# A change to a kernel

A Trainium2 kernel in raw Bass. Each change is traced through the code before it is run; then its result is given, and at the end why.

## The inputs

From the reference program:

~~~python
D_MODEL = 2048
BATCH = 1
SEQ = 256
DEPTH = 2
DEC_BATCH = 8
DEC_SEQ = 4
PAST_LEN = 1024
PAGE_SIZE = 128
D_A = D_MODEL // 2
A_GROUPS = 8
A_CHUNK = 128
B_HEADS = 8
B_HEAD_DIM = (D_MODEL // 2) // B_HEADS
D_B = B_HEADS * B_HEAD_DIM
MOBA_BLOCK = 256
MOBA_TOPK = 3
Q_BLOCK = 128
D_C = D_MODEL
CONV_W = 31
N_AB = (DEPTH + 1) // 2
N_CONV = DEPTH // 2
EPS = 1e-6
NEG = -1e30
kernel_name = 'hybrid_chunkmlp_moba_conformer_decode_step'
_drawn_inputs = setup_inputs
def setup_inputs(seed: int = 0) -> dict:
    key = jax.random.key(seed)
    ks = jax.random.split(key, 32)
    f = jnp.float32
    n_pages = PAST_LEN // PAGE_SIZE
    n_phys = (DEC_BATCH * n_pages * 5) // 4
    nrm = lambda k, s, sc: jax.random.normal(k, s, f) * sc
    d_ab_in = 3 * D_A + 4 * D_B
    perm = jax.random.permutation(ks[5], n_phys)[:DEC_BATCH * n_pages]
    return {
        'x_prompt': nrm(ks[0], (BATCH, SEQ, D_MODEL), 1.0),
        'x_sample': nrm(ks[1], (DEC_BATCH, DEC_SEQ, D_MODEL), 1.0),
        'cache_b_k': nrm(ks[2], (N_AB, n_phys, PAGE_SIZE, B_HEADS, B_HEAD_DIM), 1.0),
        'cache_b_v': nrm(ks[3], (N_AB, n_phys, PAGE_SIZE, B_HEADS, B_HEAD_DIM), 1.0),
        'state_c_conv': nrm(ks[4], (N_CONV, DEC_BATCH, CONV_W - 1, D_C), 0.5),
        'page_table': perm.reshape(DEC_BATCH, n_pages).astype(jnp.int32),
        'c_prompt': nrm(ks[6], (BATCH, D_MODEL), 1.0),
        'c_sample': nrm(ks[7], (DEC_BATCH, D_MODEL), 1.0),
        'ada_w': nrm(ks[8], (DEPTH, D_MODEL, 3 * D_MODEL), 0.5 * D_MODEL ** -0.5),
        'ada_b': nrm(ks[9], (DEPTH, 3 * D_MODEL), 0.01),
        'norm_g': 1.0 + nrm(ks[10], (DEPTH, D_MODEL), 0.05),
        'ab_w_in': nrm(ks[11], (N_AB, D_MODEL, d_ab_in), D_MODEL ** -0.5),
        'a_ln_g': 1.0 + nrm(ks[12], (N_AB, D_A), 0.05),
        'a_ln_b': nrm(ks[13], (N_AB, D_A), 0.05),
        'a_ws': nrm(ks[14], (N_AB, A_GROUPS, A_CHUNK, A_CHUNK), A_CHUNK ** -0.5),
        'a_bs': 1.0 + nrm(ks[15], (N_AB, A_GROUPS, A_CHUNK), 0.1),
        'ab_w_out': nrm(ks[16], (N_AB, D_A + D_B, D_MODEL), (D_A + D_B) ** -0.5),
        'c_w_in': nrm(ks[17], (N_CONV, D_MODEL, 3 * D_C), D_MODEL ** -0.5),
        'c_conv_w': nrm(ks[18], (N_CONV, CONV_W, D_C), CONV_W ** -0.5),
        'c_conv_b': nrm(ks[19], (N_CONV, D_C), 0.01),
        'c_ln_g': 1.0 + nrm(ks[20], (N_CONV, D_C), 0.05),
        'c_ln_b': nrm(ks[21], (N_CONV, D_C), 0.05),
        'c_w_out': nrm(ks[22], (N_CONV, D_C, D_MODEL), D_C ** -0.5),
        'final_norm_g': 1.0 + nrm(ks[23], (D_MODEL,), 0.05),
    }
def setup_inputs(seed=0):
    import zlib
    import numpy as np
    out = dict(_drawn_inputs(seed))
    spreads = {}
    factors = {'ada_b': 3.653, 'a_bs': 5.728, 'c_conv_b': 8.0, 'c_ln_g': 8.0, 'c_ln_b': 8.0}
    for name, (base, spread) in spreads.items():
        noise = np.random.default_rng([zlib.crc32(name.encode()), seed]).standard_normal(out[name].shape)
        drawn = base * np.exp(spread * noise) if base else spread * noise
        out[name] = __import__('jax').numpy.asarray(drawn.astype(out[name].dtype))
    for name, factor in factors.items():
        out[name] = (out[name] * factor).astype(out[name].dtype)
    return out
~~~

## The kernel

This version passes the check below. Parts that the changes do not touch are left out, as marked.

~~~python
from contextlib import ExitStack
import concourse.bass as bass
from concourse import mybir
F32 = mybir.dt.float32
F32R = mybir.dt.float32r
I32 = mybir.dt.int32
ACT = mybir.ActivationFunctionType
ALU = mybir.AluOpType
AX = mybir.AxisListType
P = 128
D = 2048
KC = D // P
SEQ = 256
NS, DS = 8, 4
SR0 = SEQ
R = SEQ + NS * DS
HEADS, HD = 8, 128
DA = 1024
GC = DA // P
# ... lines 20 to 24 left out
HALO = CW - 1
NC9 = 1 + NS
EPS = 1e-6
# ... lines 28 to 30 left out
PAIRS_QKV, PAIRS_REST, PAIRS_OUT, PAIRS_AB, PAIRS_Z = 12, 16, 8, 16, 8
P_QKV = 0
P_REST = P_QKV + PAIRS_QKV
P_OUT0 = P_REST + PAIRS_REST
P_AB = P_OUT0 + PAIRS_OUT
P_Z = P_AB + PAIRS_AB
P_OUT1 = P_Z + PAIRS_Z
X_QKV = 8
X_K = X_QKV + 6
X_REST = X_K + 8
X_OUT0 = X_REST + 12
X_AB = X_OUT0 + 2
A_QKV, A_REST, A_OUT0, A_AB = 8, 14, 18, 20
TAPROWS = 72
EXPOS = HALO + DS
def trunk(nc, x_prompt, x_sample, cache_k, cache_v, state_conv, page_table, c_prompt, c_sample, ada_w, ada_b,
# ... lines 47 to 65 left out
    with ExitStack() as ctx:
        def sb(name, shape, dt=F32):
            return ctx.enter_context(nc.sbuf_tensor(name, shape, dt))
        def sem(name):
            return ctx.enter_context(nc.semaphore(name))
        XT = sb("XT", [P, KC, R])
        HH = sb("HH", [P, KC, R], F32R)
        HL = sb("HL", [P, KC, R], F32R)
        NACT = 56 * R
        ACTS = sb("ACTS", [P, NACT])
        WRAW = sb("WRAW", [P, 4, 4, 256])
        WHI = sb("WHI", [P, 4, 4, 256], F32R)
        WLO = sb("WLO", [P, 4, 4, 256], F32R)
        XR = sb("XR", [P, 4, 2048])
        CT = sb("CT", [P, KC, 32])
        ADA = sb("ADA", [P, 48, NC9])
        VT = sb("VT", [P, 208])
        IDENT = sb("IDENT", [P, P])
# ... lines 84 to 89 stand in the diff
        RB = SCR[:, 0:R]
        SQ = [SCR[:, R:2 * R], SCR[:, 2 * R:3 * R]]
        ADAS = SCR[:, R:R + 512]
        PTAB = SCR[0:1, R + 512:R + 576].bitcast(I32)
        RZ = SCR[:, 0:2]
# ... lines 95 to 97 left out
        V_FIN = VT[:, 96:112]
        V_ADAB = VT[:, 112:208]
        def A(lo, n, parts=P):
            return ACTS[0:parts, lo:lo + n]
        def chunks(first, n):
            return A(first * R, n * R).rearrange("p (c r) -> p c r", r=R)
        Q, K, V = chunks(0, 8), chunks(8, 8), chunks(16, 8)
# ... lines 105 to 109 left out
        HOFF = KC * (SEQ + HALO + NS * EXPOS)
        HF = A(HOFF, KC * R).rearrange("p (c r) -> p c r", r=R)
        o = 24 * R
        KROW = [A(o, DA), A(o + 1024, DA), A(o + 2048, DA, 32)]
        VROW = [A(o + 3072, DA), A(o + 4096, DA)]
        PMASK = A(o + 5120, 384)
        PP = [A(o + 5504, 384), A(o + 5888, 384)]
        PPT = [A(o + 6272, 384), A(o + 6656, 384)]
# ... lines 118 to 145 left out
        GP = SEQ + HALO + NS * EXPOS
        GLU = A(0, KC * GP).rearrange("p (c n) -> p c n", n=GP)
        Y = HF
        STROW = [A(HOFF, D, 120), A(HOFF + D, D, 120)]
        EX = A(HOFF + KC * R, EXPOS * TAPROWS).rearrange("p (o l) -> p o l", l=TAPROWS)
        Z = XR[:].rearrange("p a n -> p (a n)")[:, 0:KC * R].rearrange("p (c r) -> p c r", r=R)
        YROW = [A(HOFF, D), A(HOFF + D, D), A(HOFF + 2 * D, D, 32)]
# ... lines 153 to 156 left out
        s_ident = sem("identity_built")
# ... lines 158 to 160 left out
        s_pmx, s_kv, s_res, s_res2, ada_part = (sem("pa_max"), sem("kv_stored"), sem("residual_added"),
# ... lines 162 to 165 left out
        cl_rdy, ln_mean, ln_y, ln_r, ln_s, ln_z, f_cpa, f_cpd, s_fin = (sem(n) for n in (
# ... lines 167 to 169 left out
        w_hi, w_lo, w_used = sem("w_hi"), sem("w_lo"), sem("w_used")
        acc_free = sem("acc_free")
        x_rdy = [sem(f"x_rdy{c}") for c in range(4)]
        x_used = sem("x_used")
        ada_cp, ada_tr, ada_done = sem("ada_copied"), sem("ada_turned"), sem("ada_done")
        s_sq, s_sqmm = sem("squares_ready"), sem("squares_summed")
        s_hf, s_hh, s_hl = sem("rows_normalised"), sem("input_hi"), sem("input_lo")
        s_act, s_dve, s_pool = sem("act_chain"), sem("dve_chain"), sem("pool_chain")
        s_stat, s_root = sem("statistic_ready"), sem("root_ready")
# ... lines 179 to 190 left out
        pts_rdy = sem("probs_staged")
        o_row, o_tr, o_cp = sem("o_row"), sem("o_turned"), sem("o_copied")
        g_ws, g_wst, g_wsc, g_act, g_vt, g_mix, g_bs = (sem("ws_masked"), sem("ws_turned"), sem("ws_copied"),
            sem("gate_acts"), sem("va_turned"), sem("mixed"), sem("bs_loaded"))
        st_ld, st_tr, st_cp = sem("state_loaded"), sem("state_turned"), sem("state_copied")
# ... lines 196 to 201 stand in the diff
        OUTS = [0]
        chain_n = {"act": 0, "dve": 0, "pool": 0}
        chain_sem = {"act": s_act, "dve": s_dve, "pool": s_pool}
        def link(eng, who, ins):
            chain_n[who] += 1
            ins.then_inc(chain_sem[who], 1)
            eng.wait_ge(chain_sem[who], chain_n[who])
        def bc(ap, shape):
            return ap.to_broadcast(shape)
        def part(ap):
            return ap.rearrange("p c (s i) -> p c s i", i=DS)
        def store(eng, dst, src):
            eng.dma_start(dst, src).then_inc(s_out, 16)
            OUTS[0] += 1
        def load_w(sp, p, c, w_v, col, first=False, turn=0):
# ... lines 217 to 220 left out
        def load_pair(sp, p, w_v, col, first=False, turn=0):
            for c in range(4):
                load_w(sp, p, c, w_v, col, first, turn)
        def split_hi(act, p, c, first=False):
            act.wait_ge(w_raw[c], 16 * p + 16)
            if not first:
                act.wait_ge(w_used, 4 * (p - 1) + c + 1)
            act.activation(WHI[:, c], WRAW[:, c], ACT.Copy).then_inc(w_hi, 1)
        def split_lo(eng, p, c):
            eng.wait_ge(w_hi, 4 * p + c + 1)
            eng.tensor_tensor(WLO[:, c], WRAW[:, c], WHI[:, c].bitcast(F32), ALU.subtract).then_inc(w_lo, 1)
        def split_hi4(act, p, first=False):
            for c in range(4):
                split_hi(act, p, c, first)
        def split_lo4(eng, p):
            for c in range(4):
                split_lo(eng, p, c)
        def products(pe, p, parity, inputs, first=False, turn=0):
            if not first:
                pe.wait_ge(acc_free, p - 1)
            for c in range(4):
                pe.wait_ge(w_lo, 4 * p + c + 1)
                pe.wait_ge(s_hl, inputs + 4 * c + 4)
                for kk in range(4):
                    k = 4 * ((c + turn) % 4) + kk
                    for n in range(2):
                        out = PS[:, ACC[2 * parity + n], 0:R]
                        whi, wlo = WHI[:, c, kk, n * P:(n + 1) * P], WLO[:, c, kk, n * P:(n + 1) * P]
                        s, e = c == 0 and kk == 0, c == 3 and kk == 3
                        pe.matmul(out, whi, HH[:, k, :], start=s, stop=False)
                        pe.matmul(out, whi, HL[:, k, :], start=False, stop=False)
                        last = pe.matmul(out, wlo, HH[:, k, :], start=False, stop=e)
                last.then_inc(w_used, 1)
        def copy_out(dve, p, parity, n):
            dve.wait_ge(w_used, 4 * p + 4)
            dst = A(n * R, 2 * R) if isinstance(n, int) else ACTS[:, bass.ds(n * R, 2 * R)]
            dve.tensor_copy(dst.rearrange("p (c r) -> p c r", r=R),
                            PS[:, 2 * parity:2 * parity + 2, 0:R]).then_inc(acc_free, 1)
        def add_gated(dve, p, parity, n, seq):
            dve.wait_ge(w_used, 4 * p + 4)
# ... lines 261 to 278 stand in the diff
                    sp.wait_ge(x_used, 4 * (quad - 1) + c + 1)
                for half in range(2):
                    k = 4 * c + 2 * half
                    sp.dma_start(XR[:, c, half * 1024:(half + 1) * 1024].rearrange("p (k n) -> p k n", k=2),
                                 ada_v[layer, :, k:k + 2, bass.ds(col, 512)]).then_inc(x_rdy[c], 16)
# ... lines 284 to 292 left out
        def ada_copy(act, quad, a, first=False):
            act.wait_ge(x_used, 4 * quad + 4)
            if not first:
                act.wait_ge(ada_tr, a)
            act.activation(ADAS, PS[:, M0, :], ACT.Copy).then_inc(ada_cp, 1)
        def ada_turn(pe, a, first=False):
# ... lines 299 to 303 left out
            last.then_inc(ada_tr, 1)
        def ada_reduce(dve, a, b, layer):
            dve.wait_ge(ada_tr, a + 1)
            dst = ADA[:, bass.ds(4 * b, 4), :]
            src = PS[:, M1, :].rearrange("p (m j r) -> p m r j", m=4, j=4)[:, :, 0:NC9, :]
            dve.tensor_reduce(dst, src, AX.X, ALU.add).then_inc(ada_part, 1)
            dve.wait_ge(ada_part, a + 1)
            bias = V_ADAB[:, bass.ds(48 * layer + 4 * b, 4)]
            dve.tensor_tensor(dst, dst, bc(bias.unsqueeze(2), [P, 4, NC9]), ALU.add).then_inc(ada_done, 1)
        def scale_times_gain(dve, layer):
            sc = ADA[:, 16:32, :]
            link(dve, "dve", dve.tensor_scalar(sc, sc, 1.0, None, ALU.add))
            link(dve, "dve", dve.tensor_tensor(sc, sc, bc(V_NORM[:, 16 * layer:16 * layer + 16].unsqueeze(2), [P, 16, NC9]), ALU.mult))
        def squares(act, src, n, base):
            for k in range(n):
                if base + k >= 2:
                    act.wait_ge(s_sqmm, base + k - 1)
                act.activation(SQ[k % 2], src[:, k, :], ACT.Square).then_inc(s_sq, 1)
        def sum_squares(pe, n, base, bank):
            for k in range(n):
                pe.wait_ge(s_sq, base + k + 1)
                pe.matmul(PS[:, bank, 0:R], ONES[:], SQ[k % 2], start=k == 0, stop=k == n - 1).then_inc(s_sqmm, 1)
        def variance_inverse(dve, base, bank, width, stat):
            dve.wait_ge(s_sqmm, base)
            link(dve, "dve", dve.tensor_scalar(RB, PS[:, bank, 0:R], 1.0 / width, EPS, ALU.mult, ALU.add))
            dve.reciprocal(RB, RB).then_inc(s_stat, 1)
        def root(act, n):
            act.wait_ge(s_stat, n)
            act.activation(RB, RB, ACT.Sqrt).then_inc(s_root, 1)
        def normalise(dve, n, base):
            dve.wait_ge(s_root, n)
            xs, hs = part(XT[:, :, SR0:R]), part(HF[:, :, SR0:R])
            link(dve, "dve", dve.tensor_tensor(HF[:, :, SR0:R], XT[:, :, SR0:R],
                                               bc(RB[:, SR0:R].unsqueeze(1), [P, KC, NS * DS]), ALU.mult))
            link(dve, "dve", dve.tensor_tensor(hs, hs, bc(ADA[:, 16:32, 1:NC9].unsqueeze(3), [P, KC, NS, DS]), ALU.mult))
            link(dve, "dve", dve.tensor_tensor(hs, hs, bc(ADA[:, 0:16, 1:NC9].unsqueeze(3), [P, KC, NS, DS]), ALU.add))
            for k in range(KC + 2):
                if k < KC:
                    dve.tensor_tensor(HF[:, k, 0:SEQ], XT[:, k, 0:SEQ], RB[:, 0:SEQ], ALU.mult).then_inc(s_hf, 1)
                if k >= 2:
                    lo_part(dve, HF, k - 2, k - 2, base + k - 2)
        def lo_part(dve, src, k, dst, count):
            dve.wait_ge(s_hh, count + 1)
            dve.tensor_tensor(HL[:, dst, :], src[:, k, :], HH[:, dst, :].bitcast(F32), ALU.subtract).then_inc(s_hl, 1)
        def modulate(act, hf_base, used):
            if used:
                act.wait_ge(w_used, used)
            for k in range(KC):
                act.wait_ge(s_hf, hf_base + k + 1)
                link(act, "act", act.activation(HF[:, k, 0:SEQ], HF[:, k, 0:SEQ], ACT.Identity,
                                                bias=ADA[:, k, 0:1], scale=ADA[:, 16 + k, 0:1]))
                act.activation(HH[:, k, :], HF[:, k, :], ACT.Copy).then_inc(s_hh, 1)
        def start_act(act):
            act.wait_ge(s_cz, 1)
            act.dma_start(CROW[0:1, :], c_prompt).then_inc(s_crow, 16)
            act.dma_start(CROW[1:NC9, :], c_sample).then_inc(s_crow, 16)
# ... lines 360 to 363 left out
            for t, rows in ((norm_g.rearrange("l (k p) -> (l k) p", p=P), 32),
# ... lines 365 to 370 left out
                act.dma_start(VROWS1[at:at + rows, :], t).then_inc(s_vec, 16)
# ... lines 372 to 379 left out
            with act.Fori(4, 6) as a:
                ada_copy(act, a, a)
            act.wait_ge(ada_tr, 6)
            act.wait_ge(s_setup_cp, 4 + KC)
            squares(act, XT, KC, 0)
            act.wait_ge(s_sqmm, KC)
            act.dma_start(PTAB, page_table.rearrange("(a s) t -> a (s t)", a=1)).then_inc(s_ptab, 16)
            with act.Fori(6, 8) as a:
                ada_copy(act, a, a)
            root(act, 1)
# ... lines 390 to 396 stand in the diff
            last.then_inc(s_setup_pe, 1)
            pe.wait_ge(s_vec, 9 * 16)
            pe.transpose(PS[:, M2, 0:112], VROWS1, IDENT[0:112, 0:112])
            pe.transpose(PS[:, M2, 112:208], VROWS2, IDENT[0:96, 0:96]).then_inc(s_setup_pe, 1)
            pe.wait_ge(s_setup_cp, 1)
            for k in range(KC):
                last = pe.transpose(PS[:, M3, k * CW:(k + 1) * CW], CWROW[:, k * P:(k + 1) * P], IDENT[0:CW, 0:CW])
            last.then_inc(s_setup_pe, 1)
            pe.wait_ge(s_consts, 1)
            pe.transpose(PS[:, ACC[3], 0:P], ROWSEED, IDENT[:]).then_inc(s_setup_pe, 1)
# ... lines 407 to 428 left out
        def start_dve(dve):
            dve.wait_ge(s_setup_pe, 1)
            dve.tensor_copy(CT[:], PS[:, M3, :].rearrange("p (k c) -> p k c", c=32)).then_inc(s_setup_cp, 1)
            dve.wait_ge(s_setup_pe, 2)
            dve.tensor_copy(VT[:], PS[:, M2, 0:208]).then_inc(s_setup_cp, 1)
            dve.wait_ge(s_setup_pe, 3)
            dve.tensor_copy(CWT[:], PS[:, M3, 0:KC * CW].rearrange("p (k c) -> p k c", c=CW)).then_inc(s_setup_cp, 1)
# ... lines 436 to 449 left out
            for k in range(KC):
                dve.wait_ge(s_setup_pe, 5 + k)
                dve.tensor_copy(XT[:, k, :], PS[:, ACC[k % 4], 0:R]).then_inc(s_setup_cp, 1)
            with dve.Fori(4, 6) as a:
                ada_reduce(dve, a, a, 0)
            variance_inverse(dve, KC, M3, D, 1)
            with dve.Fori(6, 8) as a:
                ada_reduce(dve, a, a, 0)
            dve.wait_ge(ada_done, 8)
            scale_times_gain(dve, 0)
            split_lo4(dve, 0)
            normalise(dve, 1, 0)
        def start_pool(pool):
            pool.memset(CROW, 0.0).then_inc(s_cz, 1)
            link(pool, "pool", pool.memset(IDENT[:], 0.0))
# ... lines 465 to 470 stand in the diff
                      allow_small_or_imprecise_dtypes=True)
            for h in range(HEADS):
                last = pool.memset(seed[32:33, :, h, :], SLOPES[h])
            link(pool, "pool", last)
            pool.sem_inc(s_consts, 1)
            pool.iota(BIAS, [[1, PAST]], base=-PAST, channel_multiplier=0, allow_small_or_imprecise_dtypes=True)
            pool.iota(IOTA4, [[0, NS], [1, DS]], base=0, channel_multiplier=0, allow_small_or_imprecise_dtypes=True)
            link(pool, "pool", pool.memset(OMASK, 0.0))
# ... lines 479 to 483 left out
            pool.sem_inc(s_consts, 1)
# ... lines 485 to 509 left out
        def qkv_dve(dve):
# ... lines 511 to 520 left out
            dve.wait_ge(acc_free, 12)
            dve.tensor_scalar(Q, Q, QSCALE, None, ALU.mult).then_inc(s_qs, 1)
        ROW_FILLS = ([(K, rt, half) for rt in range(3) for half in range(2)]
                     + [(V, rt, half) for rt in range(2) for half in range(2)])
        def rows_pe(pe):
            pe.wait_ge(acc_free, 12)
            for f, (t, rt, half) in enumerate(ROW_FILLS):
                if f >= 4:
                    pe.wait_ge((s_rowc, s_rowc2)[f % 2], (f - 4) // 2 + 1)
                rows = P if rt < 2 else NS * DS
# ... lines 531 to 538 left out
        def row_copy(eng, f):
            t, rt, half = ROW_FILLS[f]
            rows = P if rt < 2 else NS * DS
            dst = (KROW if f < 6 else VROW)[rt][:, half * 512:(half + 1) * 512]
# ... lines 543 to 563 left out
        def prompt_pe(pe):
# ... lines 565 to 568 left out
            for h in range(HEADS + 2):
                if h < HEADS:
                    if h >= 2:
                        pe.wait_ge(s_pb, h - 1)
                    bank = ACC[h % 2]
# ... lines 574 to 584 left out
                if 0 <= g < HEADS:
# ... lines 586 to 588 left out
                    bank, pt = (M2, M3)[g % 2], PPT[g % 2]
# ... lines 590 to 686 left out
        def kphase_act(act):
# ... lines 688 to 692 left out
            for b in range(2):
                with act.Fori(0, 4) as tp:
                    for j in range(4):
                        for hh in (0, 2):
                            dst = kt_wait(act, 4 * b + tp, j, hh)
# ... lines 698 to 705 left out
        def kphase_dve(dve):
# ... lines 707 to 722 left out
            for b in range(2):
                with dve.Fori(0, 4) as tp:
                    q = 4 * b + tp
                    for j in range(4):
                        for hh in (1, 3):
                            dst = kt_wait(dve, q, j, hh)
# ... lines 729 to 811 left out
        def o_place(dve, b):
            dve.wait_ge(o_tr, b + 1)
            for h in range(HEADS):
                src = PS[:, M2 + h // 4, (h % 4) * P:(h % 4 + 1) * P].rearrange("p (j g q) -> p j g q", j=4, g=HEADS)[:, :, h, :]
                dst = Q[:, h, SR0 + 16 * b:SR0 + 16 * b + 16].rearrange("p (j q) -> p j q", j=4)
# ... lines 817 to 847 left out
        MIXS = A(24 * R + 2048, 256).rearrange("p (g s t) -> p g s t", g=GC, s=NS)
        MIXT = A(16 * R + 2048, 256).rearrange("p (g s t) -> p g s t", g=GC, s=NS)
# ... lines 850 to 915 left out
        def gmlp_dve(dve):
            dve.wait_ge(g_mean, 1)
            link(dve, "dve", dve.tensor_scalar(RB, PS[:, M0, 0:R], 1.0 / DA, None, ALU.mult))
            dve.tensor_tensor(VA, VA, bc(RB.unsqueeze(1), [P, GC, R]), ALU.subtract).then_inc(g_ln, 1)
            dve.wait_ge(g_act, 3)
            dve.wait_ge(o_cp, 2)
            dve.tensor_tensor(Q, Q, ZB, ALU.mult).then_inc(g_yb, 1)
# ... lines 923 to 925 left out
            dve.wait_ge(s_root, 2)
            link(dve, "dve", dve.tensor_tensor(VA, VA, bc(RB.unsqueeze(1), [P, GC, R]), ALU.mult))
            for k in range(GC):
                dve.tensor_scalar(VA[:, k, :], VA[:, k, :], V_ALNG[:, k:k + 1], V_ALNB[:, k:k + 1], ALU.mult, ALU.add).then_inc(g_vn, 1)
            dve.wait_ge(g_wst, 1)
            dve.tensor_copy(WST, PS[:, M2:M3 + 1, :].rearrange("p a (g t) -> p (a g) t", t=P)).then_inc(g_wsc, 1)
            for x in range(2):
                dve.wait_ge(g_vt, 2 * x + 2)
                dve.tensor_copy(VAROW[:, x, 512:1024], PS[:, ACC[2 * x + 1], :]).then_inc(g_vcd, 1)
            dve.wait_ge(g_vt, 5)
            dve.tensor_copy(AVROW[:, 512:1024], PS[0:NS * DS, M3, :]).then_inc(g_av, 1)
# ... lines 937 to 940 left out
            for s in range(DS):
                n = DS - s
                w = W4.rearrange("p (g t s) -> p g t s", g=GC, t=DS)[:, :, s:, s].unsqueeze(2)
                dst = MIXS if s == 0 else MIXT
# ... lines 945 to 958 left out
            dve.tensor_tensor(VA, VA, ZA, ALU.mult).then_inc(g_ya, 1)
            for k in range(GC):
                lo_part(dve, VA, k, k, KC + GC + k)
        def out0_pe(pe):
            pe.wait_ge(g_mr, GC)
            with pe.Fori(0, 2) as i:
                p = P_OUT0 + 4 * i
                ada_sum_block(pe, X_OUT0 + i, A_OUT0 + i)
                products(pe, p, 0, KC, turn=2)
                products(pe, p + 1, 1, KC, turn=2)
# ... lines 969 to 995 stand in the diff
            pool.wait_ge(s_kv, 16 * 6)
            pool.memset(GLU[:, :, 0:HALO], 0.0).then_inc(s_zero, 1)
            for t in range(2):
                pool.dma_start(STROW[t], state_conv[0, 4 * t:4 * t + 4].rearrange("s w d -> (s w) d")).then_inc(st_ld, 16)
            store(pool, conv_sample[0, :, 0:HALO - DS, :], state_conv[0, :, DS:HALO, :])
        def state_pe(pe):
            pe.wait_ge(st_ld, 32)
            for f in range(8):
                t, g = f // 4, f % 4
                bank = (M2, M3)[f % 2]
                if f >= 2:
                    pe.wait_ge(st_cp, f - 1)
                for x in range(4):
                    last = pe.transpose(PS[:, bank, x * 120:(x + 1) * 120], STROW[t][:, (4 * g + x) * P:(4 * g + x + 1) * P],
                                        IDENT[0:120, 0:120])
                last.then_inc(st_tr, 1)
        def state_act(act):
            for f in range(8):
                t, g = f // 4, f % 4
                act.wait_ge(st_tr, f + 1)
                dst = GLU[:, 4 * g:4 * g + 4, SEQ + HALO:GP].rearrange("p c (s o) -> p c s o", o=EXPOS)
# ... lines 1017 to 1034 stand in the diff
            dve.tensor_copy(GLU[:, bass.ds(m, 2), HALO:HALO + SEQ], PS[:, 0:2, 0:SEQ])
            dst = GLU[:, bass.ds(m, 2), SEQ + HALO:GP].rearrange("p c (s o) -> p c s o", o=EXPOS)[:, :, :, HALO:EXPOS]
            dve.tensor_copy(dst, part(PS[:, 0:2, SR0:R])).then_inc(acc_free, 1)
        def glu_gate(dve, d):
            m = 2 * d
            dve.wait_ge(acc_free, P_AB + 2 * d + 2)
            sig = Y[:, bass.ds(m, 2), :]
            g = GLU[:, bass.ds(m, 2), HALO:HALO + SEQ]
            dve.tensor_tensor(g, g, sig[:, :, 0:SEQ], ALU.mult)
            g = GLU[:, bass.ds(m, 2), SEQ + HALO:GP].rearrange("p c (s o) -> p c s o", o=EXPOS)[:, :, :, HALO:EXPOS]
            dve.tensor_tensor(g, g, part(sig[:, :, SR0:R]), ALU.mult).then_inc(s_glu, 1)
        def sigmoid_b(act, d):
            act.wait_ge(w_used, 4 * (P_AB + 2 * d + 1) + 4)
            act.wait_ge(acc_free, P_AB + 2 * d + 1)
            act.activation(Y[:, bass.ds(2 * d, 2), :], PS[:, 2:4, 0:R], ACT.Sigmoid).then_inc(acc_free, 1)
        def spread(act, m, piece, first=False):
# ... lines 1051 to 1055 left out
            src = bass.AP(tensor=gp.tensor, offset=gp.offset, ap=[gp.ap[0], [1, hi - lo], [4, 64]])
            act.activation(EX[:, lo:hi, 0:64], src, ACT.Copy)
            srcs = g[:, SEQ + HALO:GP].rearrange("p (s o) -> p o s", o=EXPOS)[:, lo:hi, :]
            act.activation(EX[:, lo:hi, 64:TAPROWS], srcs, ACT.Copy).then_inc(s_ex, 1)
        TAPN = CW + 1
        def taps(dve, m, w0, w1):
            y = Y[:, bass.ds(m, 1), :].rearrange("p c r -> p (c r)")
            n0 = TAPN * m
            for w in range(w0, w1):
# ... lines 1065 to 1068 left out
                src = EX[:, w:w + DS, :].rearrange("p o l -> p (o l)")
                tap = CWT[:, bass.ds(m, 1), w:w + 1].rearrange("p a b -> p (a b)")
                dst = y if w % 2 == 0 else RB
# ... lines 1072 to 1077 left out
                else:
                    ins = dve.scalar_tensor_tensor(dst, src, tap, dst, ALU.mult, ALU.add)
                ins.then_inc(s_tap, 1)
            if w1 == CW:
                dve.wait_ge(s_tap, n0 + CW)
                dve.tensor_tensor(y, y, RB, ALU.add).then_inc(s_tap, 1)
# ... lines 1084 to 1095 left out
        def spread_part(act, m, p, s, last=False):
# ... lines 1097 to 1166 left out
        def z_act(act):
            for i in range(2):
                for s in range(4):
                    p = P_Z + 4 * i + s
                    act.wait_ge(w_used, 4 * p + 4)
                    n = 2 * (p - P_Z)
                    act.activation(Z[:, n:n + 2, :], PS[:, 2 * (s % 2):2 * (s % 2) + 2, 0:R], ACT.Silu).then_inc(acc_free, 1)
# ... lines 1174 to 1182 left out
        def cln_pool(pool):
            pool.wait_ge(s_tap, TAPN * KC)
            pool.tensor_copy(CL[:, :, 0:HALO], GLU[:, :, SEQ:SEQ + HALO])
            src = GLU[:, :, SEQ + HALO:GP].rearrange("p c (s o) -> p c s o", o=EXPOS)[:, :, :, HALO:EXPOS]
            pool.tensor_copy(CL[:, :, HALO:62].rearrange("p c (s i) -> p c s i", i=DS), src).then_inc(cl_rdy, 1)
        def cln_pe(pe):
            for k in range(KC):
                pe.wait_ge(s_tap, TAPN * (k + 1))
                last = pe.matmul(PS[:, M0, 0:R], ONES[:], Y[:, k, :], start=k == 0, stop=k == KC - 1)
            last.then_inc(ln_mean, 1)
            pe.wait_ge(cl_rdy, 1)
            pe.wait_ge(acc_free, P_OUT1)
# ... lines 1195 to 1208 stand in the diff
            for k in range(KC + 4):
                if k < KC:
                    dve.tensor_tensor(Y[:, k, :], Y[:, k, :], RB, ALU.mult).then_inc(ln_r, 1)
                if 2 <= k < KC + 2:
                    dve.wait_ge(ln_s, k - 1)
                    dve.tensor_tensor(YN[:, k - 2, :].rearrange("p (l i) -> p l i", i=DS),
                                      Y[:, k - 2, :].rearrange("p (i l) -> p l i", i=DS),
                                      Z[:, k - 2, :].rearrange("p (l i) -> p l i", i=DS), ALU.mult).then_inc(ln_z, 1)
# ... lines 1217 to 1223 stand in the diff
                    act.wait_ge(s_sqmm, base + k - 1)
                act.activation(SQ[k % 2], Y[:, k, :], ACT.Square).then_inc(s_sq, 1)
            root(act, 4)
            act.wait_ge(w_used, 4 * P_OUT1)
            for k in range(KC + 2):
                if k < KC:
                    act.wait_ge(ln_r, k + 1)
                    act.activation(Y[:, k, :], Y[:, k, :], ACT.Silu, bias=V_CLNB[:, k:k + 1], scale=V_CLNG[:, k:k + 1]).then_inc(ln_s, 1)
                if k >= 2:
                    act.wait_ge(ln_z, k - 1)
# ... lines 1234 to 1279 stand in the diff
            pool.wait_ge(cp_cp, 1)
            store(pool, conv_prompt[0, 0], CPROW[0:HALO])
            for s in range(NS):
                store(pool, conv_sample[0, s, HALO - DS:HALO, :], CPROW[HALO + DS * s:HALO + DS * s + DS])
        def rest_col(n):
            return 256 * (24 + n if n < 4 else n - 4)
        @block.sync
        def _(sp):
# ... lines 1288 to 1319 left out
            for i in range(8):
                load_pair(sp, P_OUT0 + i, wout_v, 256 * i, turn=2)
                if i in (1, 5):
                    load_ada(sp, X_OUT0 + 1 + i // 4, 1, 512 * (7 + i // 4))
            for i in range(4):
                for s in range(4):
                    d = 2 * i + s // 2
                    load_pair(sp, P_AB + 4 * i + s, cin_v, 256 * d + D * (s % 2))
                if i < 3:
                    load_ada(sp, X_AB + i + 1, 1, 512 * (9 + i))
            with sp.Fori(0, 8) as i:
# ... lines 1331 to 1344 stand in the diff
        def _(pe):
            start_pe(pe)
            qkv_pe(pe)
            rows_pe(pe)
            prompt_pe(pe)
            kphase_pe(pe)
            rest_pe(pe)
# ... lines 1352 to 1358 stand in the diff
            out1_pe(pe)
        @block.scalar
        def _(act):
            start_act(act)
# ... lines 1363 to 1424 left out
~~~

## The check

Each version is built for the chip and then run in the instruction-level simulator with its race detector on. The run must end, and the outputs must be finite and agree with the reference within bounds. A version can fail by a data race, a semaphore race, a deadlock, NaN or inf, wrong values, a read of memory that it has not written, or a refusal by the build. The simulator fills memory that was never written with NaN and refuses most reads of bytes that still belong to an earlier tile.

## Change 1, to the kernel above

~~~diff
--- before.py
+++ after.py
@@ -84,6 +84,7 @@
         ONES = sb("ONES", [P, P])
         SCR = sb("SCR", [P, 3 * R])
         CWT = sb("CWT", [P, KC, CW])
+        RT = sb("RT", [P, 4])
         PS = ctx.enter_context(nc.psum_tensor("PS", [P, 8, 512], F32))
         ACC = [0, 1, 2, 3]
         M0, M1, M2, M3 = 4, 5, 6, 7
@@ -196,6 +197,9 @@
         s_glu, s_ex, s_tap = sem("glu_ready"), sem("taps_spread"), sem("taps_done")
         cp_tr, cp_cp = sem("conv_rows_turned"), sem("conv_rows_copied")
         f_tr, f_row = sem("final_turned"), sem("final_scaled")
+        n1_sq, n1_add, n1_sum, n1_mod = sem("x1_squares"), sem("x1_squares_added"), sem("x1_squares_summed"), sem("x1_modulated")
+        n2_sq, n2_add, n2_sum = sem("x2_squares"), sem("x2_squares_added"), sem("x2_squares_summed")
+        f_end0, f_end1 = sem("y_by_dve"), sem("y_by_act")
         s_out = sem("outputs_stored")
         s_zero = sem("halo_zeroed")
         block = ctx.enter_context(nc.Block())
@@ -261,18 +265,18 @@
             if seq is not None:
                 dve.wait_ge(s_res, seq)
             gate = ADA[:, bass.ds(32 + n, 2), :]
-            tmp = RB[:, 0:64].rearrange("p (c s i) -> p c s i", c=2, i=DS)
             acc = PS[:, 2 * parity:2 * parity + 2, SR0:R]
-            dve.tensor_tensor(tmp, part(acc), bc(gate[:, :, 1:NC9].unsqueeze(3), [P, 2, NS, DS]),
+            dve.tensor_tensor(part(acc), part(acc), bc(gate[:, :, 1:NC9].unsqueeze(3), [P, 2, NS, DS]),
                               ALU.mult).then_inc(s_res2, 1)
             for x in range(2):
                 xt = XT[:, bass.ds(n + x, 1), 0:SEQ].rearrange("p c r -> p (c r)")
                 g0 = ADA[:, bass.ds(32 + n + x, 1), 0:1].rearrange("p a b -> p (a b)")
-                last = dve.scalar_tensor_tensor(xt, PS[:, 2 * parity + x, 0:SEQ], g0, xt, ALU.mult, ALU.add)
-            last.then_inc(acc_free, 1)
+                dve.scalar_tensor_tensor(xt, PS[:, 2 * parity + x, 0:SEQ], g0, xt, ALU.mult, ALU.add)
             dve.wait_ge(s_res2, (0 if seq is None else seq) + 1)
             xs = XT[:, bass.ds(n, 2), SR0:R]
-            dve.tensor_tensor(xs, xs, tmp.rearrange("p c s i -> p c (s i)"), ALU.add).then_inc(s_res, 1)
+            dve.tensor_tensor(xs, acc, xs, ALU.add).then_inc(s_res, 1)
+            dve.wait_ge(s_res, (0 if seq is None else seq) + 1)
+            dve.sem_inc(acc_free, 1)
         def load_ada(sp, quad, layer, col, first=False):
             for c in range(4):
                 if not first:
@@ -390,7 +394,7 @@
             split_hi4(act, 0, first=True)
             modulate(act, 0, 0)
         def start_pe(pe):
-            pe.wait_ge(s_ident, 2)
+            pe.wait_ge(s_ident, 3)
             pe.wait_ge(s_silu, 1)
             for k in range(KC):
                 last = pe.transpose(PS[:, M3, k * 32:(k + 1) * 32], CROW[:, k * P:(k + 1) * P], IDENT[0:32, 0:32])
@@ -465,6 +469,7 @@
             pool.affine_select(out=IDENT[:], in_=IDENT[:], compare_op=ALU.not_equal, fill=1.0, base=0,
                                pattern=[[-1, P]], channel_multiplier=1).then_inc(s_ident, 1)
             pool.memset(ONES[:], 1.0).then_inc(s_ident, 1)
+            pool.memset(RT[:], 1.0).then_inc(s_ident, 1)
             link(pool, "pool", pool.memset(ROWSEED, 0.0))
             seed = ROWSEED.rearrange("p (j h q) -> p j h q", j=4, h=HEADS)
             pool.iota(ROWSEED[0:1, :], [[0, 4], [0, HEADS], [1, DS]], base=0, channel_multiplier=0,
@@ -969,27 +974,41 @@
                 ada_turn(pe, A_OUT0 + i)
                 products(pe, p + 2, 0, KC, turn=2)
                 products(pe, p + 3, 1, KC, turn=2)
+        SQ2 = [A(13536 + 2 * R * x, 2 * R).rearrange("p (c r) -> p c r", r=R) for x in range(3)]
+        S2 = A(13536 + 6 * R, 2 * R).rearrange("p (c r) -> p c r", r=R)
+        def pair_square(act, x):
+            act.wait_ge(s_res, x + 1)
+            if x >= 3:
+                act.wait_ge(n1_add, x - 2)
+            act.activation(SQ2[x % 3], XT[:, 2 * x:2 * x + 2, :], ACT.Square).then_inc(n1_sq, 1)
+        def pair_add(dve, x):
+            dve.wait_ge(n1_sq, x + 1)
+            if x == 0:
+                dve.tensor_copy(S2, SQ2[0]).then_inc(n1_add, 1)
+            else:
+                dve.wait_ge(n1_add, x)
+                dve.tensor_tensor(S2, S2, SQ2[x % 3], ALU.add).then_inc(n1_add, 1)
         def out0_act(act):
-            for i in range(2):
-                p = P_OUT0 + 4 * i
-                if i:
-                    split_hi4(act, p)
-                ada_copy(act, X_OUT0 + i, A_OUT0 + i)
-                split_hi4(act, p + 1)
-                split_hi4(act, p + 2)
-                split_hi4(act, p + 3)
+            for x in range(8):
+                if x:
+                    split_hi4(act, P_OUT0 + x)
+                if x in (0, 4):
+                    ada_copy(act, X_OUT0 + x // 4, A_OUT0 + x // 4)
+                if x >= 2:
+                    pair_square(act, x - 2)
         def out0_dve(dve):
-            for i in range(4):
-                p = P_OUT0 + 2 * i
-                if i:
+            for x in range(8):
+                p = P_OUT0 + x
+                if x:
                     split_lo4(dve, p)
-                    add_gated(dve, p - 1, 1, 4 * i - 2, 2 * i - 1)
-                if i in (1, 3):
-                    ada_reduce(dve, A_OUT0 + i // 2, 6 + i // 2, 1)
-                split_lo4(dve, p + 1)
-                add_gated(dve, p, 0, 4 * i, 2 * i if i else None)
+                    add_gated(dve, p - 1, (x - 1) % 2, 2 * x - 2, x - 1 if x > 1 else None)
+                if x in (2, 6):
+                    ada_reduce(dve, A_OUT0 + x // 4, 6 + x // 4, 1)
+                if x >= 3:
+                    pair_add(dve, x - 3)
             add_gated(dve, P_AB - 1, 1, 14, 7)
-            scale_times_gain(dve, 1)
+            for x in range(5, 8):
+                pair_add(dve, x)
         def state_pool(pool):
             pool.wait_ge(s_hl, 2 * KC)
             pool.wait_ge(g_avst, 16)
@@ -1017,18 +1036,51 @@
                 act.activation(dst[:, :, 4 * t:4 * t + 4, 0:HALO],
                                PS[:, (M2, M3)[f % 2], 0:480].rearrange("p (c s w) -> p c s w", c=4, w=HALO),
                                ACT.Copy).then_inc(st_cp, 1)
+        def norm1_pe(pe):
+            pe.wait_ge(n1_add, 8)
+            pe.wait_ge(st_cp, 8)
+            for x in range(2):
+                last = pe.matmul(PS[:, M3, 0:R], ONES[:], S2[:, x, :], start=x == 0, stop=x == 1)
+            last.then_inc(n1_sum, 1)
         def norm1_act(act):
+            pair_square(act, 6)
+            pair_square(act, 7)
+            act.activation(RT[:, 3:4], RT[:, 3:4], ACT.Sqrt)
             split_hi4(act, P_AB)
-            act.wait_ge(s_res, 8)
-            act.wait_ge(ada_tr, A_AB)
-            squares(act, XT, KC, KC + GC)
-            act.wait_ge(s_sqmm, 2 * KC + GC)
             root(act, 3)
-            modulate(act, KC, 4 * P_AB)
+            act.wait_ge(w_used, 4 * P_AB)
+            for k in range(KC):
+                if k % 2 == 0:
+                    act.wait_ge(s_hf, KC + k // 4 + 1)
+                    link(act, "act", act.activation(HF[:, k, 0:SEQ], HF[:, k, 0:SEQ], ACT.Identity,
+                                                    bias=ADA[:, k, 0:1], scale=ADA[:, 16 + k, 0:1]))
+                else:
+                    act.wait_ge(n1_mod, k // 2 + 1)
+                act.activation(HH[:, k, :], HF[:, k, :], ACT.Copy).then_inc(s_hh, 1)
         def norm1_dve(dve):
-            variance_inverse(dve, 2 * KC + GC, M3, D, 3)
+            scale_times_gain(dve, 1)
+            dve.wait_ge(n1_sum, 1)
+            link(dve, "dve", dve.tensor_scalar(RB, PS[:, M3, 0:R], 1.0 / D, EPS, ALU.mult, ALU.add))
+            dve.reciprocal(RB, RB).then_inc(s_stat, 1)
             dve.wait_ge(st_tr, 8)
-            normalise(dve, 3, 2 * KC)
+            dve.wait_ge(s_root, 3)
+            for q in range(5):
+                if q < 4:
+                    ks = slice(4 * q, 4 * q + 4)
+                    hs = part(HF[:, ks, SR0:R])
+                    link(dve, "dve", dve.tensor_tensor(HF[:, ks, SR0:R], XT[:, ks, SR0:R],
+                                                       bc(RB[:, SR0:R].unsqueeze(1), [P, 4, NS * DS]), ALU.mult))
+                    link(dve, "dve", dve.tensor_tensor(hs, hs, bc(ADA[:, 16 + 4 * q:20 + 4 * q, 1:NC9].unsqueeze(3), [P, 4, NS, DS]), ALU.mult))
+                    link(dve, "dve", dve.tensor_tensor(hs, hs, bc(ADA[:, 4 * q:4 * q + 4, 1:NC9].unsqueeze(3), [P, 4, NS, DS]), ALU.add))
+                    dve.tensor_tensor(HF[:, ks, 0:SEQ], XT[:, ks, 0:SEQ], bc(RB[:, 0:SEQ].unsqueeze(1), [P, 4, SEQ]),
+                                      ALU.mult).then_inc(s_hf, 1)
+                    dve.wait_ge(s_hf, KC + q + 1)
+                    for k in (4 * q + 1, 4 * q + 3):
+                        dve.tensor_scalar(HF[:, k, 0:SEQ], HF[:, k, 0:SEQ], ADA[:, 16 + k, 0:1], ADA[:, k, 0:1],
+                                          ALU.mult, ALU.add).then_inc(n1_mod, 1)
+                if q:
+                    for k in range(4 * q - 4, 4 * q):
+                        lo_part(dve, HF, k, k, 2 * KC + k)
         def glu_in(dve, d):
             m = 2 * d
             dve.wait_ge(w_used, 4 * (P_AB + 2 * d) + 4)
@@ -1195,14 +1247,14 @@
             for k in range(KC):
                 last = pe.transpose(PS[0:62, ACC[k // 4], (k % 4) * P:(k % 4 + 1) * P], CL[:, k, :], IDENT[:])
             last.then_inc(cp_tr, 1)
-            sum_squares(pe, KC, 2 * KC + GC, M1)
+            sum_squares(pe, KC, KC + GC, M1)
             pe.wait_ge(cp_cp, 1)
         def cln_dve(dve):
             dve.wait_ge(ln_mean, 1)
             link(dve, "dve", dve.tensor_scalar(RB, PS[:, M0, 0:R], 1.0 / D, None, ALU.mult))
             for k in range(KC):
                 dve.tensor_tensor(Y[:, k, :], Y[:, k, :], RB, ALU.subtract).then_inc(ln_y, 1)
-            variance_inverse(dve, 3 * KC + GC, M1, D, 4)
+            variance_inverse(dve, 2 * KC + GC, M1, D, 4)
             dve.wait_ge(s_root, 4)
             dve.wait_ge(cl_rdy, 1)
             dve.wait_ge(cp_tr, 1)
@@ -1217,7 +1269,7 @@
                 if k >= 4:
                     lo_part(dve, YN, k - 4, k - 4, 3 * KC + k - 4)
         def cln_act(act):
-            base = 2 * KC + GC
+            base = KC + GC
             for k in range(KC):
                 act.wait_ge(ln_y, k + 1)
                 if k >= 2:
@@ -1234,46 +1286,105 @@
                     act.activation(HH[:, k - 2, :], YN[:, k - 2, :], ACT.Copy).then_inc(s_hh, 1)
             act.wait_ge(cp_tr, 1)
             act.activation(CPROW.rearrange("p (a n) -> p a n", a=4), PS[0:62, 0:4, :], ACT.Copy).then_inc(cp_cp, 1)
+        YF = chunks(0, KC)
+        SF = SCR[:, R:3 * R].rearrange("p (c r) -> p c r", r=R)
+        TURNS = [(), (), (), (0, 1), (2,), (3, 4), (5,), (6, 7)]
+        def final_turn(pe, f):
+            g, rt = f // 3, f % 3
+            rows = P if rt < 2 else NS * DS
+            pe.wait_ge(f_row, 4 * g + 4)
+            if f >= 2:
+                pe.wait_ge((f_cpa, f_cpd)[f % 2], f // 2)
+            for x in range(4):
+                last = pe.transpose(PS[0:rows, FB[f], x * P:(x + 1) * P], YF[:, 4 * g + x, rt * P:rt * P + rows], IDENT[:])
+            last.then_inc(f_tr, 1)
+        FB = [(M0, M1)[f % 2] for f in range(9)] + [M0, M1, ACC[1]]
         def out1_pe(pe):
-            with pe.Fori(0, 4) as i:
-                products(pe, P_OUT1 + 2 * i, 0, 3 * KC)
-                products(pe, P_OUT1 + 2 * i + 1, 1, 3 * KC)
-            sum_squares(pe, KC, 3 * KC + GC, M0)
-            for f in range(12):
-                rt, g = f // 4, f % 4
+            for x in range(8):
+                products(pe, P_OUT1 + x, x % 2, 3 * KC)
+                for f in TURNS[x]:
+                    final_turn(pe, f)
+            pe.wait_ge(acc_free, P_OUT1 + 7)
+            for f in range(8, 12):
+                final_turn(pe, f)
+            pe.wait_ge(n2_add, 8)
+            for rt in range(3):
                 rows = P if rt < 2 else NS * DS
-                pe.wait_ge(f_row, 4 * g + 4)
-                if f >= 8:
-                    pe.wait_ge((f_cpa, f_cpd)[f % 2], (f - 8) // 2 + 1)
-                for x in range(4):
-                    bank = (ACC + [M1, M2, M3, M0])[f % 8]
-                    last = pe.transpose(PS[0:rows, bank, x * P:(x + 1) * P], YF[:, 4 * g + x, rt * P:rt * P + rows], IDENT[:])
-                last.then_inc(f_tr, 1)
-        YF = chunks(0, KC)
+                for x in range(2):
+                    last = pe.matmul(PS[0:rows, ACC[0], rt:rt + 1], SF[:, x, rt * P:rt * P + rows], ONES[:, 0:1],
+                                     start=x == 0, stop=x == 1)
+            last.then_inc(n2_sum, 1)
+        def last_square(act, x):
+            act.wait_ge(s_res, 8 + x + 1)
+            if x:
+                act.wait_ge(n2_add, x)
+            act.activation(PS[:, M2:M3 + 1, 0:R], XT[:, 2 * x:2 * x + 2, :], ACT.Square).then_inc(n2_sq, 1)
+            for k in (2 * x, 2 * x + 1):
+                act.activation(YF[:, k, :], XT[:, k, :], ACT.Identity, scale=V_FIN[:, k:k + 1]).then_inc(f_row, 1)
+        def last_add(dve, x):
+            dve.wait_ge(n2_sq, x + 1)
+            if x == 0:
+                dve.tensor_copy(SF, PS[:, M2:M3 + 1, 0:R]).then_inc(n2_add, 1)
+            else:
+                dve.wait_ge(n2_add, x)
+                dve.tensor_tensor(SF, PS[:, M2:M3 + 1, 0:R], SF, ALU.add).then_inc(n2_add, 1)
+        def row_view(f):
+            g, rt = f // 3, f % 3
+            rows = P if rt < 2 else NS * DS
+            return YROW[rt][:, 512 * g:512 * g + 512], PS[0:rows, FB[f], :], rows, rt
         def out1_act(act):
-            with act.Fori(1, 8) as i:
-                split_hi4(act, P_OUT1 + i)
-            act.wait_ge(s_res, 16)
-            squares(act, XT, KC, 3 * KC + GC)
-            root(act, 5)
-            for f in range(0, 12, 2):
-                final_copy(nc.scalar, act, f).then_inc(f_cpa, 1)
-        def final_copy(eng, q, f):
-            rt, g = f // 4, f % 4
-            rows = P if rt < 2 else NS * DS
-            q.wait_ge(f_tr, f + 1)
-            dst, src = YROW[rt][:, g * 512:(g + 1) * 512], PS[0:rows, (ACC + [M1, M2, M3, M0])[f % 8], :]
-            return eng.activation(dst, src, ACT.Copy) if eng is nc.scalar else eng.tensor_copy(dst, src)
+            for x in range(8):
+                for f in TURNS[x - 1] if x else ():
+                    if f % 2 == 0:
+                        row_copy_out(act, f)
+                if x < 7:
+                    split_hi4(act, P_OUT1 + x + 1)
+                if x:
+                    last_square(act, x - 1)
+            last_square(act, 7)
+            act.activation(RT[:, 3:4], RT[:, 3:4], ACT.Sqrt)
+            for f in (6, 8):
+                row_copy_out(act, f)
+            act.wait_ge(s_stat, 5)
+            act.activation(RT[:, 0:3], RT[:, 0:3], ACT.Sqrt).then_inc(s_root, 1)
+            act.wait_ge(s_root, 5)
+            act.wait_ge(f_cpd, 4)
+            act.activation(YROW[1][:, 0:1536], YROW[1][:, 0:1536], ACT.Identity, scale=RT[:, 1:2])
+            act.wait_ge(f_tr, 11)
+            dst, src, rows, rt = row_view(10)
+            act.activation(dst, src, ACT.Identity, scale=RT[0:rows, rt:rt + 1]).then_inc(f_end1, 1)
+        def row_copy_out(act, f):
+            act.wait_ge(f_tr, f + 1)
+            dst, src, rows, rt = row_view(f)
+            act.activation(dst, src, ACT.Copy).then_inc(f_cpa, 1)
+        def row_copy_dve(dve, f):
+            dve.wait_ge(f_tr, f + 1)
+            dst, src, rows, rt = row_view(f)
+            dve.tensor_copy(dst, src).then_inc(f_cpd, 1)
         def out1_dve(dve):
-            with dve.Fori(0, 4) as i:
-                add_gated(dve, P_OUT1 + 2 * i, 0, 4 * i, 8 + 2 * i)
-                add_gated(dve, P_OUT1 + 2 * i + 1, 1, 4 * i + 2, 9 + 2 * i)
-            variance_inverse(dve, 4 * KC + GC, M0, D, 5)
+            for x in range(8):
+                for f in TURNS[x - 1] if x else ():
+                    if f % 2:
+                        row_copy_dve(dve, f)
+                add_gated(dve, P_OUT1 + x, x % 2, 2 * x, 8 + x)
+                if x:
+                    last_add(dve, x - 1)
+            dve.memset(RT[:, 0:3], 1.0)
+            last_add(dve, 7)
+            row_copy_dve(dve, 7)
+            dve.wait_ge(n2_sum, 1)
+            dve.tensor_scalar(RT[:, 0:2], PS[:, ACC[0], 0:2], 1.0 / D, EPS, ALU.mult, ALU.add)
+            link(dve, "dve", dve.tensor_scalar(RT[0:NS * DS, 2:3], PS[0:NS * DS, ACC[0], 2:3], 1.0 / D, EPS, ALU.mult, ALU.add))
+            dve.reciprocal(RT[:, 0:3], RT[:, 0:3]).then_inc(s_stat, 1)
             dve.wait_ge(s_root, 5)
-            for k in range(KC):
-                dve.scalar_tensor_tensor(YF[:, k, :], XT[:, k, :], V_FIN[:, k:k + 1], RB, ALU.mult, ALU.mult).then_inc(f_row, 1)
-            for f in range(1, 12, 2):
-                final_copy(nc.vector, dve, f).then_inc(f_cpd, 1)
+            dve.wait_ge(f_cpa, 5)
+            dve.wait_ge(f_tr, 12)
+            dve.wait_ge(f_cpd, 4)
+            for rt in (0, 2):
+                rows = P if rt < 2 else NS * DS
+                dve.tensor_scalar(YROW[rt][:, 0:1536], YROW[rt][:, 0:1536], RT[0:rows, rt:rt + 1], None, ALU.mult)
+                dst, src, rows, rt = row_view(9 + rt)
+                dve.tensor_scalar(dst, src, RT[0:rows, rt:rt + 1], None, ALU.mult).then_inc(f_end0, 1)
         def out1_pool(pool):
             with pool.Fori(1, 8) as i:
                 split_lo4(pool, P_OUT1 + i)
@@ -1331,14 +1442,11 @@
                 load_pair(sp, P_Z + i, cin_v, 2 * D + 256 * i)
             with sp.Fori(0, 8) as i:
                 load_pair(sp, P_OUT1 + i, cout_v, 256 * i)
-            sp.wait_ge(f_cpa, 2)
-            sp.wait_ge(f_cpd, 2)
+            sp.wait_ge(f_end0, 1)
             sp.dma_start(yp_v[0:P], YROW[0]).then_inc(s_fin, 16)
-            sp.wait_ge(f_cpa, 4)
-            sp.wait_ge(f_cpd, 4)
+            sp.wait_ge(f_end1, 1)
             sp.dma_start(yp_v[P:2 * P], YROW[1]).then_inc(s_fin, 16)
-            sp.wait_ge(f_cpa, 6)
-            sp.wait_ge(f_cpd, 6)
+            sp.wait_ge(f_end0, 2)
             sp.dma_start(ys_v, YROW[2]).then_inc(s_fin, 16)
             sp.wait_ge(s_fin, 48)
         @block.tensor
@@ -1352,7 +1460,7 @@
             gmlp_pe(pe)
             out0_pe(pe)
             state_pe(pe)
-            sum_squares(pe, KC, KC + GC, M3)
+            norm1_pe(pe)
             ab_pe(pe)
             z_pe(pe)
             cln_pe(pe)
~~~

### Trace

1. Hunks, in order.
 - New SBUF tensor `RT` [P, 4].
 - Ten new semaphores: `n1_sq`, `n1_add`, `n1_sum`, `n1_mod`, `n2_sq`, `n2_add`, `n2_sum`, `f_end0`, `f_end1` and no reuse of names (nine in fact; corrected here).
 - `add_gated`: the product goes into the PSUM accumulator instead of `RB`; `acc_free` comes from a `sem_inc` after a wait on `s_res`.
 - `start_pe` waits `s_ident` 3; the pool memsets `RT`.
 - Out0: `SQ2` and `S2` in ACTS, `pair_square`, `pair_add`, loops of 8.
 - Norm1: one-bank sum in M3, `s_hf` per four chunks, odd chunks modulated on DVE.
 - `cln_*`: the `s_sq`/`s_sqmm` base drops by KC.
 - Out1: `last_square` through M2/M3, `SF` in SCR, turns through the `FB` banks, row scales in `RT`.
 - Sync stores wait on `f_end0`/`f_end1`; PE calls `norm1_pe`.

2. Space. XT, HH, HL take 55296 bytes; ACTS 64512; the three weight buffers 49152; XR 32768; CT 2048; ADA 1728; VT 832; IDENT and ONES 1024; SCR 3456; CWT 1984. The sum is 212800. `RT` adds 16, or 32 if padded, giving 212832. The Trainium skill (SBUF) gives about 208 KiB usable, 212992 bytes. It fits.

3. `RT` first write: `pool.memset(RT[:], 1.0).then_inc(s_ident, 1)`. First read is ACT's `RT[:, 3:4]` Sqrt in `norm1_act`. PE waits `s_ident` 3 before everything, and ACT has waited on PE since (`s_sqmm` and others). The write is ordered. All three `s_ident` increments come from Pool in order.

4. `add_gated`. Inputs of the first product are `part(acc)` in PSUM and ADA in SBUF, so only one PSUM tensor. Call x=1 in out0: `seq` None, waits `s_res2` 1, then `s_res` 1. Call x=2: `seq` 1, waits `s_res` 1, `s_res2` 2, `s_res` 2. The last out0 call has `seq` 7 and ends at 8. Out1 uses 8+x, ending at 16. Could PE reuse the accumulator early? `dve.sem_inc(acc_free, 1)` stands behind `dve.wait_ge(s_res, ...+1)`, so the final read has completed. Closed.

5. Out0 squares. R is 288. `SQ2` spans 13536 to 15264, `S2` to 15840, ACTS ends at 16128. HF spans 8928 to 13536 and `STROW` ends at 13024, so neither overlaps. `EX` starts at 13536 and overlaps, but ACT's later spreads follow `root(act, 3)`, which follows DVE's wait on `n1_sum`. What the gMLP phase holds above 13536 is left out. Rotation: pair x=3 reuses slot 0 and waits `n1_add` 1, which pair 0's add gives. Pair 7 waits `n1_add` 5. DVE adds pairs 0 to 4 in the loop and 5 to 7 afterwards, each after `n1_sq` x+1.

6. Does out0 deadlock? At ACT x=2, `pair_square(0)` needs `s_res` 1, from DVE x=1, which needs `w_hi` of pair 1 (already issued) and PE's first pair. At x=7, `pair_square(5)` needs `s_res` 6 from DVE x=6, whose `ada_reduce` comes after its add. PE's `ada_turn` needs ACT's copy at x=4, and that needs `x_used` from `ada_sum_block`, which precedes the products. No cycle.

7. Norm1. M3 is written after `st_cp` 8, so the state turns have been read. `s_hf` starts at 16; ACT waits 17, 17, 18, 18 for even k=0, 2, 4, 6 and 20 for 14. DVE increments to 17 through 20. Odd k waits `n1_mod` k//2+1: k=1 gives 1, k=3 gives 2, k=15 gives 8. These match DVE's order. `lo_part` waits `s_hh` 33+k after both halves of a chunk are written. `scale_times_gain` uses ADA 16:32, blocks 4 to 7, and block 7 is reduced at out0 x=6.

8. Removed norm1 squares: cln bases become KC+GC = 24, with DVE waiting for 40. `sum_squares` in cln begins from 24 too. The final one is gone, so nothing printed expects more.

9. Out1 accumulation. `last_square(0)` writes M2/M3, `last_add(0)` reads them, and `last_square(1)` waits `n2_add` 1. `SF` covers SCR 288 to 864, which last held cln's squares; DVE has waited for their sums. Each `last_add` has one PSUM input. Closed.

10. The turns. `FB` is nine alternating entries followed by `[M0, M1, ACC[1]]`:
 f=0 M0, 1 M1, 2 M0, 3 M1, 4 M0, 5 M1, 6 M0, 7 M1, 8 M0, 9 M0, 10 M1, 11 ACC[1].
 The guard is `pe.wait_ge((f_cpa, f_cpd)[f % 2], f // 2)`. At f=2 it waits `f_cpa` 1, the copy of f=0 out of M0. At f=3 it waits `f_cpd` 1, the copy of f=1 out of M1. At f=8 it waits `f_cpa` 4, the copy of f=6 out of M0. These suit a parity rotation.

11. Does the guard fit f=9? The bank is M0, whose last contents are f=8. The guard is `f_cpd` 4, which is DVE's `row_copy_dve(dve, 7)` out of M1. The copy of f=8 is ACT's, in `for f in (6, 8): row_copy_out(act, f)`, and signals `f_cpa` 5. The only other wait is `f_row` 16, from `last_square(act, 7)`, which ACT issues before both row copies. So neither wait covers the copy of f=8.

12. Is there an indirect order? ACT's copy of f=8 waits `f_tr` 9, raised by PE's last transpose of f=8. PE then goes straight to f=9's waits. `f_cpd` 4 needs `f_tr` 8, `n2_sq` 8 and DVE's earlier work, none of which includes `f_cpa` 5. DVE's own `dve.wait_ge(f_cpa, 5)` comes after `f_cpd` 4. PE's wait for `f_cpa` 5 comes only at f=10, after f=9's transposes are issued. Thus PE writes M0 while ACT's read of `PS[0:32, M0, :]` for f=8 is unordered with it. Partitions 0 to 31 and all 512 columns are shared: f=9 has 128 rows, f=8 has 32. The Trainium skill (PSUM) says a TensorE write and a ScalarE read of one bank and quadrant at once is a collision, and that readers mostly get wrong data.

13. Remaining places. f=10 in M1 follows f=7, covered by `f_cpd` 4. f=11 in ACC[1] is covered by `acc_free` P_OUT1+7. The sum in ACC[0] likewise. `RT[:, 0:3]` is memset before the row statistics, so rows above 32 in column 2 hold 1.0 and stay finite. The stores follow the last scaling on each row set. Whether `CL` or `CPROW` overlap the earlier-written `YF`/`YROW` depends on left-out lines.

14. Weighing. No space, legality or counting fault showed before out1. The unguarded reuse of M0 by f=9 is a missing order on every schedule, and PE can run into it immediately after signalling f=8. Wrong sample rows might also result, but the race detector should meet the unordered accesses first. The forecast is a data race on PSUM bank M0 between PE's turn 9 and ACT's copy of turn 8.

Verdict before the run: it fails with a data race (chance of passing: 4 in 100).

### Result

The version failed with a data race.

~~~text
PsumBankConflict: PSUM bank conflict (core 0): Activation READ(PS) and the earlier PE WRITE(PS) both use PSUM bank 4, partitions 0-31, and nothing orders them: the earlier instruction is PE instruction #8415 and engine Activation is only synchronized with PE instructions through #8411.
Prior Instruction I-7518 :  PE Matmult out=[dt.float32@PS_set+2432:[[4096, 128], [1, 128]]] in=[dt.float32@IDENT_set:[[128, 128], [1, 128]], dt.float32@ACTS_set+4320:[[16128, 128], [1, 128]]] start_tensor_calc=True stop_tensor_calc=True is_transpose=True tile_size=(128, 128) tile_position=(0, 0)  update:S[final_turned]++1
Current Instruction I-9139 : ACT Activation wait:S[final_turned]>=9 out=[dt.float32@ACTS_set+14048:[[16128, 32], [1, 512]]] in=[dt.float32@PS_set+2048:[[4096, 32], [1, 512]], 0, 1, 0] func=ActivationFunctionType.Copy  update:S[final_by_act]++1
~~~

## Why change 1 failed

Another version passed the same check. Against the failing version:

~~~diff
--- before.py
+++ after.py
@@ -1293,19 +1293,20 @@
             g, rt = f // 3, f % 3
             rows = P if rt < 2 else NS * DS
             pe.wait_ge(f_row, 4 * g + 4)
-            if f >= 2:
+            if 2 <= f < 9:
                 pe.wait_ge((f_cpa, f_cpd)[f % 2], f // 2)
             for x in range(4):
                 last = pe.transpose(PS[0:rows, FB[f], x * P:(x + 1) * P], YF[:, 4 * g + x, rt * P:rt * P + rows], IDENT[:])
             last.then_inc(f_tr, 1)
-        FB = [(M0, M1)[f % 2] for f in range(9)] + [M0, M1, ACC[1]]
+        FB = [(M0, M1)[f % 2] for f in range(9)] + ACC[1:]
         def out1_pe(pe):
             for x in range(8):
                 products(pe, P_OUT1 + x, x % 2, 3 * KC)
                 for f in TURNS[x]:
                     final_turn(pe, f)
-            pe.wait_ge(acc_free, P_OUT1 + 7)
-            for f in range(8, 12):
+            final_turn(pe, 8)
+            pe.wait_ge(acc_free, P_OUT1 + 8)
+            for f in range(9, 12):
                 final_turn(pe, f)
             pe.wait_ge(n2_add, 8)
             for rt in range(3):
~~~

The message names PSUM bank 4, which is `M0`. `FB` gives bank `M0` to turn 8 and again to turn 9, because nine alternating entries end on `M0` and `[M0, M1, ACC[1]]` starts on it.

The guard goes by parity. At f=9 it is `f_cpd` 4, DVE's copy of turn 7 out of M1. `f_row` 16 comes from `last_square(act, 7)`, before ACT's copies of turns 6 and 8. Nothing makes PE wait for `f_cpa` 5, the copy of turn 8, before turn 9's transposes.

That copy is I-9139: it waits `final_turned` >= 9 and reads PS+2048 on 32 partitions. I-7518 writes PS+2432 (2048 + 3·128) from ACTS+4320 (15·288), so it is the last transpose of turn 9. ACT is ordered only through PE #8411, while this write is #8415.

The deciding rule is in the message and the PSUM page: two engines on one bank and quadrant need an order.

The repair's `FB` tail `ACC[1:]` moves turns 9 to 11 to banks 1 to 3, and `acc_free` P_OUT1 + 8 proves DVE has finished reading them. Turn 8 keeps its `f_cpa` 4 guard. This cures the fault. A chip is exposed as well: a collision error with wrong reads, or sample rows overwritten before they are copied. In the original kernel, banks were reused eight turns later behind a matching guard.

The trace in hindsight. The forecast was right, and by the true cause. Steps 10 to 12 decided it: the written-out `FB` list showed `M0` at f=8 and f=9, the guard reduced to `f_cpd` 4, and no indirect order was found. The message confirms partitions 0 to 31 and both instructions.

Step 1 says "Ten new semaphores"; nine are declared, as the same line corrects. The other counts recompute: 212800 bytes, 8928 and 13536, `s_hf` 17 to 20, base 24 and wait 40, `f_cpa` 4 and 5.

Steps 5 and 13 left overlaps with unprinted buffers open. The repaired version passes with those layouts unchanged, which settles them for the simulator's check only. Step 14 named no definite second fault.

To carry over. When a PSUM bank rotation ends in an irregular tail, list bank, previous reader and guard for every turn. By itself, a guard chosen by parity waits for the copy of the previous user of its bank only if that user has the same parity; otherwise another wait has to cover that copy.
